# Two-layer macaron block: gated feed-forwards around a four-branch token mixer

A Trainium2 kernel in Tile, and a series of changes to it. Each change is traced through the code, then its result is given.

The kernel runs two layers of feed-forward, mixer and feed-forward on 512 tokens of width 1024, held transposed in eight `xt` tiles of 128 channels. Each fp32 operand of the main matmuls is split into a float32r high part and a low remainder, and TensorE sums three of the four partial products in PSUM, while ScalarE, VectorE and GpSimd do the splits, activations and sums. The mixer's pool, gMLP, convolution and top-k attention branches are Python generators whose instructions `pump` interleaves with the gate matmuls. `boundary` overlaps the last four output blocks of one sublayer, done in two token halves, with the normalisation and first matmuls of the next. Tile derives all semaphores from tile accesses and recycles tagged slots, and `pin` keeps chosen instructions in program order.

## The inputs

The reference program's inputs, by name, type and shape:

~~~text
x: float32 [1, 512, 1024]
ffn1_pre_g: float32 [2, 1024]
ffn1_post_g: float32 [2, 1024]
ffn1_w_gu: float32 [2, 1024, 5632]
ffn1_w_down: float32 [2, 2816, 1024]
mix_pre_g: float32 [2, 1024]
mix_post_g: float32 [2, 1024]
w_in: float32 [2, 1024, 6308]
gm_v_g: float32 [2, 256]
gm_ws: float32 [2, 4, 128, 128]
gm_b: float32 [2, 4, 128]
pool_w: float32 [2, 4, 64, 64]
pool_scale: float32 [2, 256]
conv_dw: float32 [2, 31, 256]
conv_b: float32 [2, 256]
conv_ln_g: float32 [2, 256]
conv_ln_b: float32 [2, 256]
w_branch: float32 [2, 4, 256, 1024]
w_out: float32 [2, 1024, 1024]
ffn2_pre_g: float32 [2, 1024]
ffn2_post_g: float32 [2, 1024]
ffn2_w_gu: float32 [2, 1024, 5632]
ffn2_w_down: float32 [2, 2816, 1024]
rel_bias: float32 [32, 4]
~~~

## The kernel

This version passes the check below.

~~~python
import math
from contextlib import ExitStack
import numpy as np
import concourse.bass as bass
import concourse.tile as tile
from concourse import mybir
from concourse.masks import make_identity
from concourse._compat import with_exitstack
F32 = mybir.dt.float32
F32R = mybir.dt.float32r
I32 = mybir.dt.int32
AF = mybir.ActivationFunctionType
ALU = mybir.AluOpType
AX = mybir.AxisListType
P = 128
N = 512
D = 1024
KD = D // P
DEPTH = 2
F = 2816
NF = F // P
GROUPS = ((0, 8), (8, 15), (15, 22))
C = 256
EPS = 1e-6
BUCKETS = 32
CONV_K = 31
TOPK = 128
NEG = -1e30
FILL = -3e38
GONE = -3.4e38
HALVES = ((0, 256), (256, 512))
FULL = (0, 512)
TAIL = 4
BANKS = ("at", "at", "mm", "mm", "mm", "at")
ACTIVE = 3
CUBIC = 0.375
V_F1PRE, V_F1POST, V_MPRE, V_MPOST, V_F2PRE, V_F2POST = 0, 8, 16, 24, 32, 40
V_PS, V_CB, V_LG, V_LB, V_DW = 48, 50, 52, 54, 56
NV = 118
T_KI, T_QI, T_Q, T_K, T_V, T_P, T_CZ, T_UV, T_G = 0, 1, 2, 4, 6, 8, 10, 14, 18
NT = 50
class Builder:
    def __init__(self, ctx, tc, a):
        self.tc, self.nc, self.a = tc, tc.nc, a
        self.sb = ctx.enter_context(tc.tile_pool(name="sb", bufs=1))
        self.ps = ctx.enter_context(tc.tile_pool(name="ps", bufs=1, space=bass.MemoryType.PSUM))
        self.n = 0
        self.c6 = -1
        self.bg = []
        self.turn = self.tick = self.pe = 0
        self.due = []
        self.pinned = False
        self.wake = {}
        self.consts()
        self.consts2()
    def t(self, shape, dt, tag, bufs):
        self.n += 1
        return self.sb.tile(shape, dt, name=f"{tag}_{self.n}", tag=tag, bufs=bufs)
    def tmp(self, dt=F32, w=N):
        return self.t([P, w], dt, "t", 12)
    def ring(self, dt=F32R):
        return self.t([P, N], dt, "h", 20)
    def pt(self, tag="mm", shape=(P, N)):
        self.n += 1
        return self.ps.tile(list(shape), F32, name=f"{tag}_{self.n}", tag=tag, bufs={"mm": 3, "at": 3, "st": 2}[tag])
    def cyc(self):
        self.c6 = (self.c6 + 1) % 6
        return self.pt(BANKS[self.c6])
    def consts(self):
        nc, sb, a = self.nc, self.sb, self.a
        self.xt = [sb.tile([P, N], F32, name=f"x{k}") for k in range(KD)]
        self.vec = sb.tile([P, DEPTH * NV], F32, name="vec")
        nc.sync.dma_start(self.vec, a["vec"])
    def first(self, sub):
        nc = self.nc
        ws = sub.head_weights()
        ws[0]()
        nc.sync.dma_start(self.xt[0], self.a["x"][:, 0, :])
        ws[1]()
        for k in range(1, KD):
            nc.sync.dma_start(self.xt[k], self.a["x"][:, k, :])
        self.new_x()
        self.split_x(sub.pre, FULL)
        ws[2]()
        ws[3]()
        sub.head(FULL)
        self.pre_sq(FULL)
        sub.ahead_weight(0)
        self.pre_stats(sub)
    def consts2(self):
        nc, sb = self.nc, self.sb
        self.ident = sb.tile([P, P], F32, name="ident")
        make_identity(nc, self.ident)
        self.ones = sb.tile([P, P], F32, name="ones")
        nc.vector.memset(self.ones, 1.0)
    def late_consts(self):
        nc, sb, a = self.nc, self.sb, self.a
        cm = self.cmask = sb.tile([P, P], F32, name="cmask")
        nc.gpsimd.memset(cm, 0.0)
        nc.gpsimd.affine_select(out=cm, in_=cm, pattern=[[-1, P]], compare_op=ALU.is_ge, fill=FILL,
                                base=0, channel_multiplier=1)
        self.inv = sb.tile([P, 2, 16], F32, name="inv")
        nc.sync.dma_start(self.inv, a["inv"])
        rb = sb.tile([BUCKETS, 4], F32, name="rb")
        nc.sync.dma_start(rb, a["rel_bias"])
        self.rb31 = sb.tile([P, 4], F32, name="rb31")
        rbh = a["rel_bias"]
        nc.sync.dma_start(self.rb31, bass.AP(tensor=rbh.tensor, offset=rbh.offset + 31 * 4, ap=[[0, P], [1, 4]]))
        oh = self.t([P, 1024], F32, "raw", 2)
        nc.sync.dma_start(oh[:BUCKETS, :384], a["onehot"])
        pr = self.pt("st")
        nc.tensor.matmul(pr[:4, :384], rb, oh[:BUCKETS, :384], start=True, stop=True)
        rl = self.tmp()
        nc.vector.tensor_copy(rl[:4, :384], pr[:4, :384])
        dr = a["rlin"]
        nc.sync.dma_start(dr, rl[:4, :384])
    def late_consts2(self):
        nc, sb, dr = self.nc, self.sb, self.a["rlin"]
        rev = self.t([P, 4, 256], F32, "raw", 2)
        nc.sync.dma_start(rev, bass.AP(tensor=dr.tensor, offset=dr.offset, ap=[[1, P], [384, 4], [1, 256]]))
        anti = self.tmp(w=P)
        nc.gpsimd.memset(anti, 0.0)
        nc.gpsimd.affine_select(out=anti, in_=anti, pattern=[[1, P]], compare_op=ALU.not_equal, fill=1.0,
                                base=-(P - 1), channel_multiplier=1)
        self.tb = sb.tile([P, 4, 256], F32, name="tb")
        for j in range(2):
            pj = self.pt("st")
            nc.tensor.matmul(pj, anti, rev[:, 2 * j:2 * j + 2, :], start=True, stop=True)
            nc.scalar.activation(self.tb[:, 2 * j:2 * j + 2, :], pj, AF.Copy)
    def v(self, l, off, n=1):
        return self.vec[:, l * NV + off:l * NV + off + n]
    def pump(self, ns):
        self.tick += 1
        while ns > 0:
            ready = [g for g in self.bg[:ACTIVE] if self.wake.get(g, 0) <= self.tick]
            if not ready:
                return
            g = ready[self.turn % len(ready)]
            self.turn += 1
            try:
                v = next(g)
                if isinstance(v, tuple):
                    v, k = v
                    self.wake[g] = self.tick + k
                ns -= max(v, 1)
            except StopIteration:
                self.bg.remove(g)
    def finish(self, gs):
        while any(g in self.bg for g in gs):
            self.pump(1000)
    def weights(self, src, n, ring=False, raw=None, far=False):
        nc = self.nc
        raw = raw or self.t([P, 1024], F32, "raw", 2)
        nc.sync.dma_start(raw[:, :n], src)
        if ring:
            hs, ls = [], []
            for i in range(2):
                h, lo = self.ring(), self.ring()
                r = raw[:, i * N:(i + 1) * N]
                nc.scalar.activation(h, r, AF.Copy)
                nc.gpsimd.tensor_tensor(lo, r, h.bitcast(F32), op=ALU.subtract)
                hs.append(h)
                ls.append(lo)
            return hs, ls
        h = self.t([P, 1024], F32R, "wH", 4)
        lo = self.t([P, 1024], F32R, "wL", 4)
        self.pin(nc.scalar.activation(h[:, :n], raw[:, :n], AF.Copy))
        if far:
            self.pin(nc.scalar.activation(lo[:, :n], raw[:, :n], AF.Copy, scale=-1.0))
            nc.gpsimd.dma_start(lo[:, :n], src, accum_op=ALU.add)
            return h, lo
        self.pin(nc.vector.tensor_tensor(lo[:, :n], raw[:, :n], h.bitcast(F32)[:, :n], op=ALU.subtract))
        return h, lo
    def pin(self, ins):
        if self.pinned:
            self.tc.keep_in_program_order(ins)
    def spare(self, i):
        return self.t([P, 2 * N], F32, "ca", 1) if i == 1 else None
    def split(self, src, h=None, lo=None, cs=FULL, scale=None):
        nc = self.nc
        h = h if h is not None else self.ring()
        lo = lo if lo is not None else self.ring()
        s = slice(*cs)
        if scale is None:
            nc.scalar.activation(h[:, s], src[:, s], AF.Copy)
            nc.vector.tensor_tensor(lo[:, s], src[:, s], h.bitcast(F32)[:, s], op=ALU.subtract)
        else:
            nc.scalar.activation(h[:, s], src[:, s], AF.Copy, scale=scale)
            nc.vector.scalar_tensor_tensor(lo[:, s], src[:, s], scale, h.bitcast(F32)[:, s],
                                           op0=ALU.mult, op1=ALU.subtract)
        return h, lo
    def after(self, ns, fn):
        self.n += 1
        self.due.append((self.pe + ns, self.n, fn))
        self.due.sort()
    def run_due(self, ever=False):
        while self.due and (ever or self.due[0][0] <= self.pe):
            self.due.pop(0)[2]()
    def mm3(self, out, pairs, first=True, last=True):
        self.mm3s([(out, pairs)], first, last)
    def mm3s(self, jobs, first=True, last=True):
        n = len(jobs[0][1])
        order = []
        for ks in (range(n - 1), range(n - 1, n)):
            order += [(k, (o, 0)) for k in ks for o in (0, 1)]
            order += [(k, (0, 1)) for k in ks]
        for i, (k, (a, b)) in enumerate(order):
            self.run_due()
            for out, pairs in jobs:
                w, m = pairs[k]
                self.pe += m[b].shape[-1] / 2.4 + 2.5
                self.nc.tensor.matmul(out, w[a], m[b], start=(first and i == 0), stop=(last and i == 3 * n - 1))
    def pairs(self, w, mv, cs):
        s = slice(*cs)
        def part(t, k):
            return t[k // 4][:, k % 4 * P:(k % 4 + 1) * P] if isinstance(t, list) else t[:, k * P:(k + 1) * P]
        return [((part(w[0], k), part(w[1], k)), (mh[:, s], ml[:, s])) for k, (mh, ml) in enumerate(mv)]
    def gemm(self, out, w, mv, cs=FULL):
        self.mm3(out[:, slice(*cs)], self.pairs(w, mv, cs))
    def gemms(self, outs, ws, mv, cs=FULL, n=2):
        for i in range(0, len(outs), n):
            jobs = [(o[:, slice(*cs)], self.pairs(w, mv, cs)) for o, w in zip(outs[i:i + n], ws[i:i + n])]
            (self.heads if n == TAIL else self.mm3s)(jobs)
    def heads(self, jobs):
        ks = range(KD)
        js = range(len(jobs))
        order = [(j, k, 0, 0) for k in ks for j in js]
        order += [(j, k, 1, 0) for j in js[:-1] for k in ks]
        order += [(j, k, 0, 1) for k in ks for j in js]
        order += [(js[-1], k, 1, 0) for k in ks]
        count = [0] * len(jobs)
        for j, k, a, b in order:
            self.run_due()
            out, pairs = jobs[j]
            w, m = pairs[k]
            count[j] += 1
            self.pe += m[b].shape[-1] / 2.4 + 2.5
            self.nc.tensor.matmul(out, w[a], m[b], start=(count[j] == 1), stop=(count[j] == 3 * KD))
    def rsqrt(self, y, v, exact=False):
        nc = self.nc
        t, h = self.s8(v.shape[-1]), self.s8(v.shape[-1])
        nc.vector.tensor_scalar(y.bitcast(I32), v.bitcast(I32), -0.5, float(0x5f3759df), op0=ALU.mult, op1=ALU.add)
        nc.vector.tensor_tensor(t, y, y, op=ALU.mult)
        nc.vector.scalar_tensor_tensor(t, t, -0.5, v, op0=ALU.mult, op1=ALU.mult)
        nc.vector.scalar_tensor_tensor(y, t, 1.5, y, op0=ALU.add, op1=ALU.mult)
        nc.vector.tensor_tensor(t, y, y, op=ALU.mult)
        nc.vector.tensor_tensor(h, t, v, op=ALU.mult)
        nc.vector.scalar_tensor_tensor(t, h, -10.0 / 3.0, h, op0=ALU.add, op1=ALU.mult)
        nc.vector.scalar_tensor_tensor(y, t, 5.0, y, op0=ALU.add, op1=ALU.mult)
        if exact:
            nc.vector.tensor_scalar(y, y, CUBIC, None, op0=ALU.mult)
    def s8(self, w):
        return self.t([P, 8], F32, "s8", 8)[:, :w]
    def compact(self, tiles, cs):
        c0, c1 = cs[0] // P, cs[1] // P
        ps = self.pt("st")
        for c in range(c0, c1):
            for i, s in enumerate(tiles):
                self.nc.tensor.matmul(ps[:, c - c0:c - c0 + 1], s[:, c * P:(c + 1) * P], self.ones[:, 0:1],
                                      start=(i == 0), stop=(i == len(tiles) - 1))
        return ps[:, :c1 - c0]
    def diag(self, r, cs, f=CUBIC):
        c0, c1 = cs[0] // P, cs[1] // P
        dg = self.tmp()
        for c in range(c0, c1):
            self.nc.vector.tensor_scalar(dg[:, c * P:(c + 1) * P], self.ident, r[:, c - c0:c - c0 + 1], f,
                                         op0=ALU.mult, op1=ALU.mult)
        return dg
    def spread(self, dg, cs):
        ps = self.pt("st")
        s = slice(*cs)
        self.nc.tensor.matmul(ps[:, s], self.ones, dg[:, s], start=True, stop=True)
        return ps
    def split_x(self, g, cs):
        for k in range(KD):
            self.split(self.xt[k], self.xh[k], self.xl[k], cs, scale=self.v(g[0], g[1] + k))
    def new_x(self):
        self.xh = [self.t([P, N], F32R, "xH", 8) for _ in range(KD)]
        self.xl = [self.t([P, N], F32R, "xL", 8) for _ in range(KD)]
    @property
    def xm(self):
        return list(zip(self.xh, self.xl))
    def pre_sq(self, cs):
        if cs[0] == 0:
            self.sqx = self.tmp()
        for k in range(KD):
            self.sq_add(self.sqx, self.xt[k], cs, k == 0, cs == HALVES[0])
    def pre_stats(self, sub):
        nc = self.nc
        rc = self.s8(4)
        self.ep = self.t([P, 4], F32, "rc", 2)
        self.rb_ = self.t([P, N], F32, "rb_", 1)
        ps = self.compact([self.sqx], FULL)
        ms = self.s8(4)
        nc.vector.tensor_scalar(ms, ps, 1.0 / D, EPS, op0=ALU.mult, op1=ALU.add)
        self.rsqrt(rc, ms)
        dg = self.diag(rc, FULL)
        nc.vector.tensor_scalar(self.ep, ms, EPS, None, op0=ALU.mult)
        self.after(5600, lambda: nc.scalar.activation(self.rb_, self.spread(dg, FULL), AF.Copy))
        sub.ahead()
    def post_stats(self, sq, cs, half):
        nc = self.nc
        c0 = cs[0] // P
        ps = self.compact([sq], cs)
        w = ps.shape[-1]
        ms, r = self.s8(w), self.s8(w)
        if half:
            nc.vector.scalar_tensor_tensor(ms, ps, 1.0 / D, self.ep_prev[:, c0:c0 + w], op0=ALU.mult, op1=ALU.add)
        else:
            nc.vector.tensor_scalar(ms, ps, 1.0 / D, EPS, op0=ALU.mult, op1=ALU.add)
        self.rsqrt(r, ms)
        return self.diag(r, cs, CUBIC * (0.5 if half else 1.0))
    def post(self, s, cs, nxt):
        dg = self.post_stats(s.sq, cs, s.half)
        steps = self.post_steps(s, cs, nxt, dg)
        self.after(3400, lambda: self.step(steps))
    def step(self, steps):
        ns = next(steps, None)
        if ns is not None:
            self.after(ns, lambda: self.step(steps))
    def post_steps(self, s, cs, nxt, dg):
        nc = self.nc
        c = slice(*cs)
        first = cs == HALVES[0]
        pb = self.spread(dg, cs)
        if first and nxt:
            self.new_x()
            self.sqx = self.tmp()
        for k in range(KD):
            u = self.tmp()
            nc.vector.scalar_tensor_tensor(u[:, c], s.o[k][:, c], self.v(s.post[0], s.post[1] + k), pb[:, c],
                                           op0=ALU.mult, op1=ALU.mult)
            e = nc.gpsimd if k % 2 and not (first and nxt) else nc.vector
            e.tensor_tensor(self.xt[k][:, c], self.xt[k][:, c], u[:, c], op=ALU.add)
            if nxt is None:
                nc.sync.dma_start(self.a["out"][:, k, c], self.xt[k][:, c])
            else:
                g = self.v(nxt.pre[0], nxt.pre[1] + k)
                nc.scalar.activation(self.xh[k][:, c], self.xt[k][:, c], AF.Copy, scale=g)
            yield 600
        if nxt is None:
            return
        for k in range(KD):
            g = self.v(nxt.pre[0], nxt.pre[1] + k)
            nc.vector.scalar_tensor_tensor(self.xl[k][:, c], self.xt[k][:, c], g, self.xh[k].bitcast(F32)[:, c],
                                           op0=ALU.mult, op1=ALU.subtract)
            yield 0
        for k in range(KD):
            self.sq_add(self.sqx, self.xt[k], cs, k == 0, first)
            yield 0
    def boundary(self, s, nxt):
        lo, hi = HALVES
        s.tail_weights()
        self.pinned = True
        if nxt:
            nxt.head_begin()
        for cs in HALVES:
            for i in range(TAIL):
                s.tail(i, cs)
                if nxt and cs == hi:
                    nxt.head_weight(i + 1)
            if cs == lo:
                self.after(900, lambda: self.post(s, lo, nxt))
        if nxt is None:
            self.post(s, hi, nxt)
            return self.run_due(True)
        self.run_due(True)
        self.after(900, lambda: self.post(s, hi, nxt))
        self.after(3000, lambda: nxt.ahead_weight(0))
        nxt.head(lo)
        self.run_due(True)
        self.pinned = False
        nxt.head(hi)
        self.pre_stats(nxt)
    def sq_add(self, acc, src, cs, first, pool=False):
        nc = self.nc
        s = slice(*cs)
        if first:
            nc.scalar.activation(acc[:, s], src[:, s], AF.Square)
        else:
            q = self.tmp()
            nc.scalar.activation(q[:, s], src[:, s], AF.Square)
            e = nc.gpsimd if pool else nc.vector
            e.tensor_tensor(acc[:, s], acc[:, s], q[:, s], op=ALU.add)
class FFN:
    half = True
    def __init__(self, b, l, name, pre, post):
        self.b, self.l, self.pre, self.post = b, l, (l, pre), (l, post)
        self.wgu, self.wdn = b.a[name + "_w_gu"], b.a[name + "_w_down"]
    def gu_weights(self, f):
        return [self.b.weights(self.wgu[self.l, f, ab], 1024) for ab in range(2)]
    def gu_evac(self, pa, pb):
        b, nc = self.b, self.b.nc
        a1 = b.tmp()
        nc.vector.tensor_tensor(a1, pa, b.rb_, op=ALU.mult)
        nc.scalar.activation(a1, a1, AF.Silu)
        hp = b.tmp()
        nc.vector.tensor_tensor(hp, pb, a1, op=ALU.mult)
        return b.split(hp)
    def head_weights(self):
        self.hw = []
        self.banks()
        return [lambda f=f, ab=ab: self.hw.append(self.b.weights(self.wgu[self.l, f, ab], 1024))
                for f in range(2) for ab in range(2)]
    def banks(self):
        b = self.b
        self.hp = [[b.pt(g) for _ in range(2)] for g in ("at", "mm")]
        b.c6 = -1
    def head_begin(self):
        self.hw = [self.b.weights(self.wgu[self.l, 0, 0], 1024, ring=True)]
    def head_weight(self, i):
        if i < TAIL:
            self.hw.append(self.b.weights(self.wgu[self.l, i // 2, i % 2], 1024, raw=self.b.spare(i), far=True))
        if i == TAIL:
            self.banks()
    def head(self, cs):
        b = self.b
        b.gemms(self.hp[0] + self.hp[1], self.hw, b.xm, cs, 2 if cs == FULL else 4)
    def ahead_weight(self, i):
        self.aw = (self.aw if i else []) + [self.b.weights(self.wgu[self.l, 2, i], 1024)]
    def ahead(self):
        b = self.b
        self.hp.append([b.pt(g) for g in BANKS[4:]])
        self.ahead_weight(1)
        for p, w in zip(self.hp[2], self.aw):
            b.gemm(p, w, b.xm)
    def dn_weights(self, d, f0, f1):
        return self.b.weights(self.wdn[self.l, d, :, f0:f1, :].rearrange("p f c -> p (f c)"), (f1 - f0) * P)
    def rest(self):
        b, nc = self.b, self.b.nc
        b.ep_prev = b.ep
        self.o = [None] * KD
        for gi, (f0, f1) in enumerate(GROUPS):
            if gi and self is b.subs[0]:
                b.late_consts() if gi == 1 else b.late_consts2()
            nxt = b.subs[min(b.subs.index(self) + 1, len(b.subs) - 1)]
            if gi == 1 and isinstance(nxt, Mix):
                nxt.params()
            hm = []
            for f in range(f0, f1):
                if f < 3:
                    pa, pb = self.hp[f]
                else:
                    wa, wb = self.gu_weights(f)
                    pa, pb = b.cyc(), b.cyc()
                    b.gemm(pa, wa, b.xm)
                    b.gemm(pb, wb, b.xm)
                hm.append(self.gu_evac(pa, pb))
            self.hm, self.g = hm, (f0, f1)
            last = gi == len(GROUPS) - 1
            if last:
                self.sq = b.tmp()
            for d in range(KD - TAIL if last else KD):
                w = self.dn_weights(d, f0, f1)
                p = b.cyc()
                b.gemm(p, w, hm)
                if gi == 0:
                    self.o[d] = b.t([P, N], F32, "y", 8)
                    nc.scalar.activation(self.o[d], p, AF.Copy)
                else:
                    nc.vector.tensor_tensor(self.o[d], p, self.o[d], op=ALU.add)
                if last:
                    b.sq_add(self.sq, self.o[d], FULL, d == 0)
    def tail_weights(self):
        b = self.b
        ds = range(KD - TAIL, KD)
        self.tw = [self.dn_weights(d, *self.g) for d in ds]
        self.tp = [b.pt(BANKS[2 + i]) for i in range(TAIL)]
    def tail(self, i, cs):
        b, nc = self.b, self.b.nc
        s, d = slice(*cs), KD - TAIL + i
        b.gemm(self.tp[i], self.tw[i], self.hm, cs)
        nc.vector.tensor_tensor(self.o[d][:, s], self.tp[i][:, s], self.o[d][:, s], op=ALU.add)
        b.sq_add(self.sq, self.o[d], cs, False, cs == HALVES[1] and i < TAIL - 1)
class Mix:
    half = False
    def __init__(self, b, l):
        self.b, self.l, self.pre, self.post = b, l, (l, V_MPRE), (l, V_MPOST)
    def w(self, i, raw=None, far=False):
        return self.b.weights(self.b.a["w_in"][self.l, i], 1024, raw=raw, far=far)
    def head_begin(self):
        self.hw = [self.b.weights(self.b.a["w_in"][self.l, 0], 1024, ring=True)]
    def head_weight(self, i):
        b = self.b
        if i < TAIL:
            self.hw.append(self.w(i, b.spare(i), True))
        if i == TAIL:
            self.hp = [b.pt(g) for g in ("at", "at", "mm", "mm")]
            b.c6 = -1
    def head(self, cs):
        b = self.b
        b.gemms(self.hp, self.hw, b.xm, cs, 4)
    def ahead_weight(self, i):
        self.aw = (self.aw if i else []) + [self.w(4 + i)]
    def ahead(self):
        b = self.b
        self.ahead_weight(1)
        for w in self.aw:
            self.hp.append(b.pt(BANKS[len(self.hp)]))
            b.gemm(self.hp[-1], w, b.xm)
    def params(self):
        b, nc, l, a = self.b, self.b.nc, self.l, self.b.a
        raw = b.t([P, 1024], F32, "raw", 2)
        nc.sync.dma_start(raw[:, :512], a["gm_ws"][l])
        nc.gpsimd.affine_select(out=raw[:, :512], in_=raw[:, :512], pattern=[[0, 4], [1, P]],
                                compare_op=ALU.is_ge, fill=0.0, base=0, channel_multiplier=-1)
        self.wsh = b.t([P, 512], F32R, "wsh", 1)
        self.wsl = b.t([P, 512], F32R, "wsl", 1)
        b.split(raw, self.wsh, self.wsl)
        self.gmb = b.t([P, 2, P], F32, "gmb", 1)
        g = a["gm_b"]
        for j in range(2):
            nc.sync.dma_start(self.gmb[64 * j:64 * j + 64],
                              bass.AP(tensor=g.tensor, offset=g.offset + (l * 4 + j) * P,
                                      ap=[[0, 64], [2 * P, 2], [1, P]]))
        self.vg = b.t([P, C], F32, "vg", 1)
        g = a["gm_v_g"]
        nc.sync.dma_start(self.vg, bass.AP(tensor=g.tensor, offset=g.offset + l * C, ap=[[0, P], [1, C]]))
        raw = b.t([P, 1024], F32, "raw", 2)
        nc.sync.dma_start(raw[:, :256], a["pool_w"][l])
        self.pwh = b.t([P, 256], F32R, "pwh", 1)
        self.pwl = b.t([P, 256], F32R, "pwl", 1)
        b.split(raw, self.pwh, self.pwl, (0, 256))
        self.ln2 = b.t([P, 4], F32, "ln2", 1)
        nc.vector.tensor_scalar(self.ln2, b.v(l, V_LG, 4), 0.5, None, op0=ALU.mult)
    def col(self, i):
        b = self.b
        if i < 6:
            return self.hp[i]
        w = self.w(i, far=True)
        p = b.pt()
        b.gemm(p, w, b.xm)
        return p
    def norm(self, i, out=None, scale=None):
        b, nc = self.b, self.b.nc
        p = self.col(i)
        if i >= T_P:
            b.pump(4000)
        z = b.tmp() if out is None else out
        if scale is None:
            nc.vector.tensor_tensor(z, p, b.rb_, op=ALU.mult)
        else:
            nc.vector.scalar_tensor_tensor(z, p, scale, b.rb_, op0=ALU.mult, op1=ALU.mult)
        return z
    def rest(self):
        b, nc, l = self.b, self.b.nc, self.l
        z = self.norm(T_KI)
        kih, kil = b.ring(), b.ring()
        nc.scalar.activation(kih[0:96], z[0:96], AF.Copy)
        nc.scalar.activation(kih[96:128], z[0:32], AF.Copy)
        khf = kih.bitcast(F32)
        nc.vector.tensor_tensor(kil[0:96], z[0:96], khf[0:96], op=ALU.subtract)
        nc.vector.tensor_tensor(kil[96:128], z[0:32], khf[0:32], op=ALU.subtract)
        pw = b.pt("at")
        for c in range(4):
            nc.tensor.transpose(pw[:, c * 32:(c + 1) * 32], z[96:128, c * P:(c + 1) * P], b.ident[96:128, 96:128])
        self.wi = b.t([P, 4, 4], F32, "wi", 1)
        nc.scalar.activation(self.wi, pw[:, :P].rearrange("p (c k) -> p c k", k=32)[:, :, 0:4], AF.Copy, scale=0.5)
        self.ki = (kih, kil)
        self.qi = b.split(self.norm(T_QI))
        self.q = [b.split(self.norm(T_Q + j, scale=0.125)) for j in range(2)]
        self.k = [b.split(self.norm(T_K + j)) for j in range(2)]
        sc, zv = {}, []
        for j, i in enumerate((3, 2)):
            sc[i] = self.scores(i)
            zv.append(self.norm(T_V + j))
        sc[1] = self.scores(1)
        zp = [self.norm(T_P)]
        self.vv = []
        for cp in range(2):
            pv = b.pt("at")
            for c in range(2):
                for j in range(2):
                    nc.tensor.transpose(pv[:, c * 256 + j * P:c * 256 + (j + 1) * P],
                                        zv[j][:, (2 * cp + c) * P:(2 * cp + c + 1) * P], b.ident)
            h, lo = b.t([P, N], F32R, "av", 4), b.t([P, N], F32R, "av", 4)
            b.split(pv, h, lo)
            self.vv.append((h, lo))
        self.busy = False
        attn = [self.attention(i, sc.get(i)) for i in range(4)]
        self.b2 = [(b.ring(), b.ring()) for _ in range(2)]
        b.bg += attn
        pool = [self.pool(zp + [self.norm(T_P + 1)])]
        b.bg[:0] = pool
        self.hpad = []
        for j in range(2):
            zg = self.norm(T_CZ + 2 + j)
            nc.scalar.activation(zg, zg, AF.Tanh, scale=0.5)
            za = self.norm(T_CZ + j, scale=0.5)
            hp = b.t([P, N + CONV_K - 1], F32, "cv", 2)
            nc.gpsimd.memset(hp[:, 0:CONV_K - 1], 0.0)
            nc.vector.scalar_tensor_tensor(hp[:, CONV_K - 1:], zg, 1.0, za, op0=ALU.add, op1=ALU.mult)
            self.hpad.append(hp)
        conv = [self.conv()]
        b.bg[:0] = conv
        zv = [self.norm(T_UV + 2 + j) for j in range(2)]
        u = []
        for j in range(2):
            z = self.norm(T_UV + j)
            nc.scalar.activation(z, z, AF.Gelu_apprx_tanh)
            u.append(z)
        gmlp = [self.gmlp(zv, u)]
        b.bg[:0] = gmlp
        self.y = [None] * KD
        self.ym = []
        b.finish(pool)
        self.gates(1, self.b1, 5000)
        b.finish(gmlp)
        self.gates(0, self.b0, 5000)
        b.finish(conv)
        self.gates(3, self.b3, 5000)
        b.finish(attn)
        self.gates(2, self.b2, 5000)
        self.o = [None] * KD
        self.sq = b.tmp()
        for d0 in range(0, KD - TAIL, 2):
            ds = range(d0, d0 + 2)
            w = [b.weights(b.a["w_out"][l, d], 1024, far=True) for d in ds]
            p = [b.cyc() for d in ds]
            b.gemms(p, w, self.ym)
            for i, d in enumerate(ds):
                self.o[d] = b.t([P, N], F32, "y", 8)
                nc.scalar.activation(self.o[d], p[i], AF.Copy)
                b.sq_add(self.sq, self.o[d], FULL, d == 0)
    def tail_weights(self):
        b = self.b
        ds = range(KD - TAIL, KD)
        self.tw = [b.weights(b.a["w_out"][self.l, d], 1024) for d in ds]
        self.tp = [b.pt(BANKS[2 + i]) for i in range(TAIL)]
        for d in ds:
            self.o[d] = b.t([P, N], F32, "y", 8)
    def tail(self, i, cs):
        b, nc = self.b, self.b.nc
        s, d = slice(*cs), KD - TAIL + i
        b.gemm(self.tp[i], self.tw[i], self.ym, cs)
        nc.scalar.activation(self.o[d][:, s], self.tp[i][:, s], AF.Copy)
        b.sq_add(self.sq, self.o[d], cs, False, cs == HALVES[1] and i < TAIL - 1)
    def gates(self, n, br, ns):
        b, nc, l = self.b, self.b.nc, self.l
        for d in range(KD):
            if d % 4 == 0:
                w = b.weights(b.a["w_branch"][l, n, d // 4], 1024, far=True)
            pz = self.col(T_G + n * KD + d)
            th = b.tmp()
            nc.vector.tensor_tensor(th, pz, b.rb_, op=ALU.mult)
            nc.scalar.activation(th, th, AF.Tanh, scale=0.5)
            pp = b.pt()
            c = (d % 4) * P
            b.mm3(pp, [((w[0][:, k * 512 + c:k * 512 + c + P], w[1][:, k * 512 + c:k * 512 + c + P]), br[k])
                       for k in range(2)])
            if self.y[d] is None:
                self.y[d] = b.t([P, N], F32, "y", 8)
                nc.vector.scalar_tensor_tensor(self.y[d], th, 1.0, pp, op0=ALU.add, op1=ALU.mult)
            else:
                nc.vector.scalar_tensor_tensor(th, th, 1.0, pp, op0=ALU.add, op1=ALU.mult)
                e = nc.vector if n == 2 else nc.gpsimd
                e.tensor_tensor(self.y[d], self.y[d], th, op=ALU.add)
            if n == 2:
                self.ym.append(b.split(self.y[d], scale=0.5))
            b.pump(ns)
    def pool(self, zs):
        b, nc, l = self.b, self.b.nc, self.l
        self.b1 = []
        for j, z in enumerate(zs):
            s = z
            for e in range(2 if j == 0 else 4):
                sh = 1 << e
                s2 = b.tmp()
                nc.gpsimd.tensor_copy(s2[:, :sh], s[:, :sh])
                nc.gpsimd.tensor_tensor(s2[:, sh:], s[:, sh:], s[:, :N - sh], op=ALU.add)
                if e == 2 * j:
                    lo = s2
                s = s2
            yield 0, 1
            for r, (src, wd) in enumerate(((lo, 2 << (2 * j)), (s, 4 << (2 * j)))):
                q = slice(64 * r, 64 * r + 64)
                nc.vector.tensor_tensor(src[q, :16], src[q, :16], b.inv[q, j, :], op=ALU.mult)
                nc.vector.tensor_tensor(z[q, :16], src[q, :16], z[q, :16], op=ALU.subtract)
                nc.vector.scalar_tensor_tensor(z[q, 16:], src[q, 16:], 1.0 / wd, z[q, 16:],
                                               op0=ALU.mult, op1=ALU.subtract)
            dm = b.split(z, b.tmp(F32R), b.tmp(F32R))
            yield 2000, 1
            p = b.pt("st")
            c = slice(j * P, (j + 1) * P)
            b.mm3(p, [((self.pwh[:, c], self.pwl[:, c]), dm)])
            self.b1.append(b.split(p, scale=b.v(l, V_PS + j)))
            yield 700
    def gmlp(self, zv, u):
        b, nc, l = self.b, self.b.nc, self.l
        ssq = b.s8(4)
        vt = []
        junk = b.tmp()
        yield 0, 1
        for cp in range(2):
            pv = b.pt("st")
            for c in range(2):
                for j in range(2):
                    nc.tensor.transpose(pv[:, c * 256 + j * P:c * 256 + (j + 1) * P],
                                        zv[j][:, (2 * cp + c) * P:(2 * cp + c + 1) * P], b.ident)
            g = b.tmp()
            nc.scalar.activation(g, pv, AF.Gelu_apprx_tanh)
            for c in range(2):
                nc.scalar.activation(junk[:, :C], g[:, c * C:(c + 1) * C], AF.Square,
                                     accum_out=ssq[:, 2 * cp + c:2 * cp + c + 1])
            vt.append(g)
        yield 0, 1
        ms, r = b.s8(4), b.s8(4)
        nc.vector.tensor_scalar(ms, ssq, 1.0 / C, EPS, op0=ALU.mult, op1=ALU.add)
        b.rsqrt(r, ms, True)
        yield 1000
        vn = []
        for cp in range(2):
            for c in range(2):
                s = slice(c * C, (c + 1) * C)
                nc.vector.scalar_tensor_tensor(vt[cp][:, s], vt[cp][:, s], r[:, 2 * cp + c:2 * cp + c + 1], self.vg,
                                               op0=ALU.mult, op1=ALU.mult)
            vn.append(b.split(vt[cp], b.t([P, N], F32R, "y", 8), b.t([P, N], F32R, "y", 8)))
            yield 1400
        yield 0, 1
        self.b0 = []
        for pr in range(2):
            mx = b.tmp()
            for cp in range(2):
                p = b.pt("st")
                w = slice(pr * 256, pr * 256 + 256)
                for c in range(2):
                    vs = slice(c * C + pr * P, c * C + pr * P + P)
                    b.mm3(p[:, c * 256:(c + 1) * 256],
                          [((vn[cp][0][:, vs], vn[cp][1][:, vs]), (self.wsh[:, w], self.wsl[:, w]))])
                for j in range(2):
                    q = slice(64 * j, 64 * j + 64)
                    nc.vector.tensor_tensor(
                        mx[q, cp * 256:(cp + 1) * 256].rearrange("p (c t) -> p c t", c=2),
                        p[q].rearrange("p (c g t) -> p c g t", c=2, g=2)[:, :, j, :],
                        self.gmb[q, pr:pr + 1, :].to_broadcast([64, 2, P]), op=ALU.add)
            nc.vector.tensor_tensor(mx, mx, u[pr], op=ALU.mult)
            self.b0.append(b.split(mx))
            yield 2600, 1
    def conv(self):
        b, nc, l = self.b, self.b.nc, self.l
        acc = []
        ca = b.t([P, 2 * N], F32, "ca", 1)
        for j in range(2):
            a = ca[:, j * N:(j + 1) * N]
            hp = self.hpad[j]
            dw = lambda t: b.v(l, V_DW + t * 2 + j)
            nc.vector.tensor_scalar(a, hp[:, 0:N], dw(0), b.v(l, V_CB + j), op0=ALU.mult, op1=ALU.add)
            yield 450
            for t in range(1, CONV_K):
                nc.vector.scalar_tensor_tensor(a, hp[:, t:t + N], dw(t), a, op0=ALU.mult, op1=ALU.add)
                if t % 2 == 0:
                    yield 1360
            acc.append(a)
        both = b.tmp()
        nc.gpsimd.tensor_tensor(both, acc[0], acc[1], op=ALU.add)
        yield 0, 1
        ps = b.compact([both], FULL)
        mu = b.s8(4)
        nc.vector.tensor_scalar(mu, ps, 1.0 / C, None, op0=ALU.mult)
        dg = b.diag(mu, FULL, 1.0)
        yield 500, 1
        pb = b.spread(dg, FULL)
        sq = []
        for j in range(2):
            nc.vector.tensor_tensor(acc[j], acc[j], pb, op=ALU.subtract)
            q = b.tmp()
            nc.scalar.activation(q, acc[j], AF.Square)
            sq.append(q)
        nc.gpsimd.tensor_tensor(sq[0], sq[0], sq[1], op=ALU.add)
        yield 1200, 1
        ps = b.compact([sq[0]], FULL)
        ms, r = b.s8(4), b.s8(4)
        nc.vector.tensor_scalar(ms, ps, 1.0 / C, EPS, op0=ALU.mult, op1=ALU.add)
        b.rsqrt(r, ms)
        dg = b.diag(r, FULL)
        yield 1500, 1
        pb = b.spread(dg, FULL)
        self.b3 = []
        for j in range(2):
            nc.vector.tensor_tensor(acc[j], acc[j], pb, op=ALU.mult)
            nc.vector.tensor_scalar(acc[j], acc[j], self.ln2[:, j:j + 1], self.ln2[:, 2 + j:3 + j],
                                    op0=ALU.mult, op1=ALU.add)
            th = b.tmp()
            nc.scalar.activation(th, acc[j], AF.Tanh)
            nc.vector.scalar_tensor_tensor(th, th, 1.0, acc[j], op0=ALU.add, op1=ALU.mult)
            self.b3.append(b.split(th))
            yield 2300
    def scores(self, i):
        b, nc = self.b, self.b.nc
        W = (i + 1) * P
        blk = slice(i * P, (i + 1) * P)
        sc = b.t([P, W], F32, f"sc{i}", 1)
        ps = [b.pt(g) for g in ("at", "at", "at", "st")]
        rows = [slice(32 * h, 32 * h + 32) for h in range(4)]
        b.mm3s([(p[:, :W], [((self.qi[0][r, blk], self.qi[1][r, blk]), (self.ki[0][r, :W], self.ki[1][r, :W]))])
                for p, r in zip(ps, rows)])
        for h, p in enumerate(ps):
            rel = b.tmp()
            nc.scalar.activation(rel[:, :W], p[:, :W], AF.Relu, scale=32 ** -0.5)
            wi = self.wi[:, i, h:h + 1]
            if h == 0:
                nc.vector.tensor_scalar(sc[:, :W], rel[:, :W], wi, None, op0=ALU.mult)
            else:
                nc.vector.scalar_tensor_tensor(sc[:, :W], rel[:, :W], wi, sc[:, :W], op0=ALU.mult, op1=ALU.add)
        nc.vector.tensor_tensor(sc[:, W - P:W], sc[:, W - P:W], b.cmask, op=ALU.add)
        return sc
    def attention(self, i, sc):
        b, nc = self.b, self.b.nc
        W = (i + 1) * P
        blk = slice(i * P, (i + 1) * P)
        pen = b.cmask
        if i:
            pen = sc
            for r in range(TOPK // 8):
                m8 = b.t([P, 8], F32, "m8", 2)
                nc.vector.max(m8, sc[:, :W])
                nc.vector.match_replace(out=sc[:, :W], in_to_replace=m8, in_values=sc[:, :W], imm_value=GONE)
                yield 2 * (60 + W * 1.06)
            nc.vector.tensor_scalar(sc[:, :W], sc[:, :W], GONE, NEG, op0=ALU.not_equal, op1=ALU.mult)
        while self.busy:
            yield 0, 1
        self.busy = True
        near = min(256, W)
        for pr in range(2):
            pm = []
            rows = [slice(64 * j, 64 * j + 64) for j in range(2)]
            ps = [b.pt("at") for _ in rows]
            b.mm3s([(p[:, :W], [((self.q[pr][0][r, blk], self.q[pr][1][r, blk]),
                                 (self.k[pr][0][r, :W], self.k[pr][1][r, :W]))]) for p, r in zip(ps, rows)])
            for j, p in enumerate(ps):
                h = 2 * pr + j
                base = b.tmp()
                nc.gpsimd.tensor_tensor(base[:, W - near:W], pen[:, W - near:W], b.tb[:, h, 256 - near:], op=ALU.add)
                if W > near:
                    nc.scalar.activation(base[:, :W - near], pen[:, :W - near], AF.Identity, bias=b.rb31[:, h:h + 1])
                nc.vector.tensor_tensor(base[:, :W], p[:, :W], base[:, :W], op=ALU.add)
                mx, sm = b.s8(1), b.s8(1)
                nc.vector.tensor_reduce(mx, base[:, :W], axis=AX.X, op=ALU.max, negate=True)
                nc.scalar.activation(base[:, :W], base[:, :W], AF.Exp, bias=mx, accum_out=sm)
                nc.vector.reciprocal(sm, sm)
                nc.scalar.activation(base[:, :W], base[:, :W], AF.Copy, scale=sm)
                pm.append(base)
                yield 300 + 2.1 * W
            yield 0, 1
            po = b.pt("at")
            for c0 in range(0, i + 1, 2):
                n = min(2, i + 1 - c0)
                p = b.pt("at")
                for c in range(n):
                    for j in range(2):
                        nc.tensor.transpose(p[:, c * 256 + j * P:c * 256 + (j + 1) * P],
                                            pm[j][:, (c0 + c) * P:(c0 + c + 1) * P], b.ident)
                th, tl = b.tmp(F32R), b.tmp(F32R)
                b.split(p, th, tl, (0, n * 256))
                yield 60 + n * 270, 1
                pairs = []
                vh, vl = self.vv[c0 // 2]
                for c in range(n):
                    vs = slice(c * 256 + pr * P, c * 256 + pr * P + P)
                    cs = slice(c * 256, c * 256 + 256)
                    pairs.append(((vh[:, vs], vl[:, vs]), (th[:, cs], tl[:, cs])))
                b.mm3(po[:, :256], pairs, c0 == 0, c0 + 2 > i)
            oh, ol = self.b2[pr]
            for j in range(2):
                q = slice(64 * j, 64 * j + 64)
                nc.scalar.activation(oh[q, blk], po[q, j * P:(j + 1) * P], AF.Copy)
                nc.vector.tensor_tensor(ol[q, blk], po[q, j * P:(j + 1) * P], oh.bitcast(F32)[q, blk],
                                        op=ALU.subtract)
            yield 400
        self.busy = False
@with_exitstack
def body(ctx: ExitStack, tc: tile.TileContext, a):
    b = Builder(ctx, tc, a)
    subs = b.subs = []
    for l in range(DEPTH):
        subs += [FFN(b, l, "ffn1", V_F1PRE, V_F1POST), Mix(b, l), FFN(b, l, "ffn2", V_F2PRE, V_F2POST)]
    b.first(subs[0])
    for s, nxt in zip(subs, subs[1:] + [None]):
        s.rest()
        b.boundary(s, nxt)
def _buckets():
    n = np.arange(-127, 257)[::-1][1:]
    n = np.maximum(255 - np.arange(384), 0).astype(np.int32)
    large = 16 + (np.log(np.maximum(n, 1).astype(np.float32) / np.float32(16)) / np.float32(math.log(128 / 16))
                  * np.float32(16)).astype(np.int32)
    return np.where(n < 16, n, np.minimum(large, 31))
def _layout(x, ffn1_pre_g, ffn1_post_g, ffn1_w_gu, ffn1_w_down, mix_pre_g, mix_post_g, w_in,
            gm_v_g, gm_ws, gm_b, pool_w, pool_scale, conv_dw, conv_b, conv_ln_g, conv_ln_b,
            w_branch, w_out, ffn2_pre_g, ffn2_post_g, ffn2_w_gu, ffn2_w_down, rel_bias):
    L = DEPTH
    o = {}
    o["x"] = x[0].reshape(N, KD, P).transpose(2, 1, 0)
    def cols(v, n):
        return v.reshape(L, n, P).transpose(2, 0, 1)
    o["vec"] = np.concatenate(
        [cols(v, KD) for v in (ffn1_pre_g, ffn1_post_g, mix_pre_g, mix_post_g, ffn2_pre_g, ffn2_post_g)]
        + [cols(v, 2) for v in (pool_scale, conv_b, conv_ln_g, conv_ln_b)] + [cols(conv_dw, 2 * CONV_K)],
        axis=2).reshape(P, L * NV)
    for nm, gu, dn in (("ffn1", ffn1_w_gu, ffn1_w_down), ("ffn2", ffn2_w_gu, ffn2_w_down)):
        o[nm + "_w_gu"] = gu.reshape(L, KD, P, 2, NF, P).transpose(0, 4, 3, 2, 1, 5).reshape(L, NF, 2, P, D)
        o[nm + "_w_down"] = dn.reshape(L, NF, P, KD, P).transpose(0, 3, 2, 1, 4)
    uv, pz, qz, kz, vz, qi, ki, wi, cz, gz = np.split(
        w_in, np.cumsum([512, 256, 256, 256, 256, 128, 32, 4, 512]), axis=2)
    pad = np.zeros((L, D, 28), w_in.dtype)
    wr = np.concatenate([ki, ki, ki, wi, pad, qi, qz, kz, vz, pz, cz, uv, gz], axis=2)
    o["w_in"] = wr.reshape(L, KD, P, NT, P).transpose(0, 3, 2, 1, 4).reshape(L, NT, P, D)
    o["w_branch"] = w_branch.reshape(L, 4, 2, P, 2, 512).transpose(0, 1, 4, 3, 2, 5).reshape(L, 4, 2, P, 1024)
    o["w_out"] = w_out.reshape(L, KD, P, KD, P).transpose(0, 3, 2, 1, 4).reshape(L, KD, P, D)
    o["gm_v_g"] = gm_v_g
    o["gm_b"] = gm_b
    o["gm_ws"] = gm_ws.transpose(0, 3, 1, 2).reshape(L, P, 512)
    pw = np.zeros((L, 2, 2, 64, 2, 64), pool_w.dtype)
    for r in range(2):
        pw[:, :, r, :, r, :] = pool_w.reshape(L, 2, 2, 64, 64)[:, :, r]
    o["pool_w"] = pw.reshape(L, 2, P, P).transpose(0, 2, 1, 3).reshape(L, P, 256)
    o["rel_bias"] = rel_bias
    o["onehot"] = (_buckets()[None, :] == np.arange(BUCKETS)[:, None]).astype(np.float32)
    inv = np.zeros((P, 2, 16), np.float32)
    for g, w in enumerate((2, 4, 8, 16)):
        inv[(g % 2) * 64:(g % 2) * 64 + 64, g // 2] = 1.0 / np.minimum(np.arange(1, 17), w)
    o["inv"] = inv
    return {k: np.ascontiguousarray(v) for k, v in o.items()}
def kernel(**inputs):
    import concourse.bacc as bacc
    from concourse.bass_utils import run_bass_kernel_spmd
    arrays = _layout(**{k: np.asarray(v) for k, v in inputs.items()})
    nc = bacc.Bacc("TRN2", target_bir_lowering=False, num_devices=1)
    arrays = {f"in_{k}_dram": v for k, v in arrays.items()}
    a = {k[3:-5]: nc.dram_tensor(k, v.shape, mybir.dt.from_np(v.dtype), kind="ExternalInput").ap()
         for k, v in arrays.items()}
    a["out"] = nc.dram_tensor("out_0_dram", (P, KD, N), F32, kind="ExternalOutput").ap()
    a["rlin"] = nc.dram_tensor("rlin", (4, 384), F32, kind="Internal").ap()
    with tile.TileContext(nc) as tc:
        body(tc, a)
    r = run_bass_kernel_spmd(nc, [arrays], core_ids=[0])
    got = r.results[0]["out_0_dram"]
    return np.ascontiguousarray(got.transpose(2, 1, 0).reshape(1, N, D))
~~~

## The check

Each version is built for the chip and then run in the instruction-level simulator with its race detector on. The run must end, and the outputs must be finite and agree with the reference within bounds. A version can fail by a data race (a PSUM bank conflict among them), a semaphore race, a deadlock, NaN or inf, wrong values, a read of memory that it has not written, or a refusal by the build. The simulator fills memory that was never written with NaN and refuses most reads of bytes that still belong to an earlier tile. Tile gives a tile its slot at its first write; tiles of one tag take their slots in the order in which the code first writes them, while other ready work may be reordered; a deadlock over slots is found when the kernel is built.

## Change 1, to the kernel above

~~~diff
--- before.py
+++ after.py
@@ -148,28 +148,35 @@
     def finish(self, gs):
         while any(g in self.bg for g in gs):
             self.pump(1000)
+    def raw(self):
+        return self.t([P, N], F32, "raw", 3)
     def weights(self, src, n, ring=False, raw=None, far=False):
         nc = self.nc
-        raw = raw or self.t([P, 1024], F32, "raw", 2)
-        nc.sync.dma_start(raw[:, :n], src)
+        cs = [slice(c, min(c + N, n)) for c in range(0, n, N)]
         if ring:
-            hs, ls = [], []
-            for i in range(2):
-                h, lo = self.ring(), self.ring()
-                r = raw[:, i * N:(i + 1) * N]
-                nc.scalar.activation(h, r, AF.Copy)
-                nc.gpsimd.tensor_tensor(lo, r, h.bitcast(F32), op=ALU.subtract)
-                hs.append(h)
-                ls.append(lo)
+            hs, ls = [self.ring() for _ in cs], [self.ring() for _ in cs]
+        else:
+            h = self.t([P, 1024], F32R, "wH", 4)
+            lo = self.t([P, 1024], F32R, "wL", 5)
+            hs, ls = [h[:, c] for c in cs], [lo[:, c] for c in cs]
+        if raw is not None:
+            nc.sync.dma_start(raw[:, :n], src)
+        for c, hc, lc in zip(cs, hs, ls):
+            r = raw[:, c] if raw is not None else self.raw()[:, :c.stop - c.start]
+            if raw is None:
+                nc.sync.dma_start(r, src[:, c])
+            self.pin(nc.scalar.activation(hc, r, AF.Copy))
+            if ring or far:
+                continue
+            self.pin(nc.vector.tensor_tensor(lc, r, hc.bitcast(F32), op=ALU.subtract))
+        if ring:
+            for c, hc, lc in zip(cs, hs, ls):
+                nc.scalar.activation(lc, hc.bitcast(F32), AF.Copy, scale=-1.0)
+                nc.gpsimd.dma_start(lc, src[:, c], accum_op=ALU.add)
             return hs, ls
-        h = self.t([P, 1024], F32R, "wH", 4)
-        lo = self.t([P, 1024], F32R, "wL", 4)
-        self.pin(nc.scalar.activation(h[:, :n], raw[:, :n], AF.Copy))
         if far:
-            self.pin(nc.scalar.activation(lo[:, :n], raw[:, :n], AF.Copy, scale=-1.0))
+            self.pin(nc.scalar.activation(lo[:, :n], h.bitcast(F32)[:, :n], AF.Copy, scale=-1.0))
             nc.gpsimd.dma_start(lo[:, :n], src, accum_op=ALU.add)
-            return h, lo
-        self.pin(nc.vector.tensor_tensor(lo[:, :n], raw[:, :n], h.bitcast(F32)[:, :n], op=ALU.subtract))
         return h, lo
     def pin(self, ins):
         if self.pinned:
~~~

The change splits each weight load that is not handed a `raw` tile into 512-column `raw` tiles through a new helper with three buffers, gives `wL` a fifth buffer, and forms the ring low parts by accumulating DMA. Two things are to be checked: whether the remaining 1024-wide two-buffer `raw` requests and the enlarged `wL` fit the tag and SBUF together, and whether each `lo` half is written in full before any matmul reads it.

`first` calls `ws[0]()`, so `weights` reaches `self.raw()` before any other line asks for the tag, and `return self.t([P, N], F32, "raw", 3)` enters `raw` with three buffers. Tiles of one tag share one set of slots, so the tag has one count. Four requests still say two: `oh`, `rev` and both `raw` tiles of `params`. In `rest` of `subs[0]`, at `gi == 1`, `b.late_consts()` stands before `nxt.params()`, and `late_consts2` comes at `gi == 2`. So `oh = self.t([P, 1024], F32, "raw", 2)` is the first request to contradict the three.

Space is a second fault. Those requests keep a `raw` slot at 4,096 bytes per partition; three of them beside five `wL` slots bring the pool to 218,976 bytes, against the about 208 KiB of the Trainium skill's page "SBUF — State Buffer". Addresses are given after tracing, so the count is met first.

Each low half gets a subtraction, or a negated copy and an accumulating DMA, over its whole slice. The build stops at `oh`.

Verdict: the build refuses it.

Result: the version was refused by the build.

~~~text
AssertionError: In a pool, same tags must have the same bufs, align_bytes and offset, but bufs 2 != 3 or align_bytes 32 != 32 or offset None != None for raw
  line 886, in body: s.rest()
  line 442, in rest: b.late_consts() if gi == 1 else b.late_consts2()
  line 109, in late_consts: oh = self.t([P, 1024], F32, "raw", 2)
  line 58, in t: return self.sb.tile(shape, dt, name=f"{tag}_{self.n}", tag=tag, bufs=bufs)
~~~

## Change 2, to the kernel above

~~~diff
--- before.py
+++ after.py
@@ -106,7 +106,7 @@
         self.rb31 = sb.tile([P, 4], F32, name="rb31")
         rbh = a["rel_bias"]
         nc.sync.dma_start(self.rb31, bass.AP(tensor=rbh.tensor, offset=rbh.offset + 31 * 4, ap=[[0, P], [1, 4]]))
-        oh = self.t([P, 1024], F32, "raw", 2)
+        oh = self.raw()
         nc.sync.dma_start(oh[:BUCKETS, :384], a["onehot"])
         pr = self.pt("st")
         nc.tensor.matmul(pr[:4, :384], rb, oh[:BUCKETS, :384], start=True, stop=True)
@@ -116,8 +116,11 @@
         nc.sync.dma_start(dr, rl[:4, :384])
     def late_consts2(self):
         nc, sb, dr = self.nc, self.sb, self.a["rlin"]
-        rev = self.t([P, 4, 256], F32, "raw", 2)
-        nc.sync.dma_start(rev, bass.AP(tensor=dr.tensor, offset=dr.offset, ap=[[1, P], [384, 4], [1, 256]]))
+        rev = [self.raw() for _ in range(2)]
+        for j, r in enumerate(rev):
+            nc.sync.dma_start(r.rearrange("p (h k) -> p h k", h=2),
+                              bass.AP(tensor=dr.tensor, offset=dr.offset + 2 * j * 384,
+                                      ap=[[1, P], [384, 2], [1, 256]]))
         anti = self.tmp(w=P)
         nc.gpsimd.memset(anti, 0.0)
         nc.gpsimd.affine_select(out=anti, in_=anti, pattern=[[1, P]], compare_op=ALU.not_equal, fill=1.0,
@@ -125,7 +128,7 @@
         self.tb = sb.tile([P, 4, 256], F32, name="tb")
         for j in range(2):
             pj = self.pt("st")
-            nc.tensor.matmul(pj, anti, rev[:, 2 * j:2 * j + 2, :], start=True, stop=True)
+            nc.tensor.matmul(pj, anti, rev[j], start=True, stop=True)
             nc.scalar.activation(self.tb[:, 2 * j:2 * j + 2, :], pj, AF.Copy)
     def v(self, l, off, n=1):
         return self.vec[:, l * NV + off:l * NV + off + n]
@@ -148,28 +151,35 @@
     def finish(self, gs):
         while any(g in self.bg for g in gs):
             self.pump(1000)
+    def raw(self):
+        return self.t([P, N], F32, "raw", 3)
     def weights(self, src, n, ring=False, raw=None, far=False):
         nc = self.nc
-        raw = raw or self.t([P, 1024], F32, "raw", 2)
-        nc.sync.dma_start(raw[:, :n], src)
+        cs = [slice(c, min(c + N, n)) for c in range(0, n, N)]
         if ring:
-            hs, ls = [], []
-            for i in range(2):
-                h, lo = self.ring(), self.ring()
-                r = raw[:, i * N:(i + 1) * N]
-                nc.scalar.activation(h, r, AF.Copy)
-                nc.gpsimd.tensor_tensor(lo, r, h.bitcast(F32), op=ALU.subtract)
-                hs.append(h)
-                ls.append(lo)
+            hs, ls = [self.ring() for _ in cs], [self.ring() for _ in cs]
+        else:
+            h = self.t([P, 1024], F32R, "wH", 4)
+            lo = self.t([P, 1024], F32R, "wL", 5)
+            hs, ls = [h[:, c] for c in cs], [lo[:, c] for c in cs]
+        if raw is not None:
+            nc.sync.dma_start(raw[:, :n], src)
+        for c, hc, lc in zip(cs, hs, ls):
+            r = raw[:, c] if raw is not None else self.raw()[:, :c.stop - c.start]
+            if raw is None:
+                nc.sync.dma_start(r, src[:, c])
+            self.pin(nc.scalar.activation(hc, r, AF.Copy))
+            if ring or far:
+                continue
+            self.pin(nc.vector.tensor_tensor(lc, r, hc.bitcast(F32), op=ALU.subtract))
+        if ring:
+            for c, hc, lc in zip(cs, hs, ls):
+                nc.scalar.activation(lc, hc.bitcast(F32), AF.Copy, scale=-1.0)
+                nc.gpsimd.dma_start(lc, src[:, c], accum_op=ALU.add)
             return hs, ls
-        h = self.t([P, 1024], F32R, "wH", 4)
-        lo = self.t([P, 1024], F32R, "wL", 4)
-        self.pin(nc.scalar.activation(h[:, :n], raw[:, :n], AF.Copy))
         if far:
-            self.pin(nc.scalar.activation(lo[:, :n], raw[:, :n], AF.Copy, scale=-1.0))
+            self.pin(nc.scalar.activation(lo[:, :n], h.bitcast(F32)[:, :n], AF.Copy, scale=-1.0))
             nc.gpsimd.dma_start(lo[:, :n], src, accum_op=ALU.add)
-            return h, lo
-        self.pin(nc.vector.tensor_tensor(lo[:, :n], raw[:, :n], h.bitcast(F32)[:, :n], op=ALU.subtract))
         return h, lo
     def pin(self, ins):
         if self.pinned:
@@ -500,7 +510,7 @@
             b.gemm(self.hp[-1], w, b.xm)
     def params(self):
         b, nc, l, a = self.b, self.b.nc, self.l, self.b.a
-        raw = b.t([P, 1024], F32, "raw", 2)
+        raw = b.raw()
         nc.sync.dma_start(raw[:, :512], a["gm_ws"][l])
         nc.gpsimd.affine_select(out=raw[:, :512], in_=raw[:, :512], pattern=[[0, 4], [1, P]],
                                 compare_op=ALU.is_ge, fill=0.0, base=0, channel_multiplier=-1)
@@ -516,7 +526,7 @@
         self.vg = b.t([P, C], F32, "vg", 1)
         g = a["gm_v_g"]
         nc.sync.dma_start(self.vg, bass.AP(tensor=g.tensor, offset=g.offset + l * C, ap=[[0, P], [1, C]]))
-        raw = b.t([P, 1024], F32, "raw", 2)
+        raw = b.raw()
         nc.sync.dma_start(raw[:, :256], a["pool_w"][l])
         self.pwh = b.t([P, 256], F32R, "pwh", 1)
         self.pwl = b.t([P, 256], F32R, "pwl", 1)
@@ -587,9 +597,8 @@
             zg = self.norm(T_CZ + 2 + j)
             nc.scalar.activation(zg, zg, AF.Tanh, scale=0.5)
             za = self.norm(T_CZ + j, scale=0.5)
-            hp = b.t([P, N + CONV_K - 1], F32, "cv", 2)
-            nc.gpsimd.memset(hp[:, 0:CONV_K - 1], 0.0)
-            nc.vector.scalar_tensor_tensor(hp[:, CONV_K - 1:], zg, 1.0, za, op0=ALU.add, op1=ALU.mult)
+            hp = b.t([P, N], F32, "cv", 2)
+            nc.vector.scalar_tensor_tensor(hp, zg, 1.0, za, op0=ALU.add, op1=ALU.mult)
             self.hpad.append(hp)
         conv = [self.conv()]
         b.bg[:0] = conv
@@ -744,11 +753,12 @@
             a = ca[:, j * N:(j + 1) * N]
             hp = self.hpad[j]
             dw = lambda t: b.v(l, V_DW + t * 2 + j)
-            nc.vector.tensor_scalar(a, hp[:, 0:N], dw(0), b.v(l, V_CB + j), op0=ALU.mult, op1=ALU.add)
+            nc.vector.tensor_scalar(a, hp, dw(CONV_K - 1), b.v(l, V_CB + j), op0=ALU.mult, op1=ALU.add)
             yield 450
-            for t in range(1, CONV_K):
-                nc.vector.scalar_tensor_tensor(a, hp[:, t:t + N], dw(t), a, op0=ALU.mult, op1=ALU.add)
-                if t % 2 == 0:
+            for s in range(1, CONV_K):
+                nc.vector.scalar_tensor_tensor(a[:, s:], hp[:, :N - s], dw(CONV_K - 1 - s), a[:, s:],
+                                               op0=ALU.mult, op1=ALU.add)
+                if s % 2 == 0:
                     yield 1360
             acc.append(a)
         both = b.tmp()
~~~

The change moves every `raw` user to 512-column tiles, gives `wL` a fifth buffer, forms ring low parts by accumulating DMA, and drops the zero padding of `cv`. Two things are to be checked: whether three `raw` slots suffice for all tiles live at once in `late_consts2`, `params` and `weights`, and whether the shifted slices in `conv` pair every tap with its causal input column.

`late_consts` writes one `raw` tile. `late_consts2` writes two, and `rev[j]` is last read by its own `nc.tensor.matmul(pj, anti, rev[j], start=True, stop=True)`; the offset `2 * j * 384` gives it heads 2j and 2j+1. In `params`, `b.split(raw, self.wsh, self.wsl)` is the last reader of the first tile and precedes the second. A `weights` call writes at most two, read by `nc.scalar.activation(hc, r, AF.Copy)` and, on the plain path, the subtraction; ring and far low parts read the high part instead. At most two tiles must be live together, and a fourth tile waits only for readers written before it, so three slots suffice.

In `conv`, `a[:, s:]` adds `hp[:, :N - s]` times `dw(CONV_K - 1 - s)`, so column n receives input column n - s with tap 30 - s. The opening `tensor_scalar` is s = 0 and fills all 512 columns with tap 30 and the bias. The loop adds s = 1 to 30, making 31 taps. Columns below s receive nothing, which is what zero history contributes.

Verdict: it passes the check.

Result: the version passed the check.

## Change 3, on top of change 2

~~~diff
--- before.py
+++ after.py
@@ -486,14 +486,14 @@
     half = False
     def __init__(self, b, l):
         self.b, self.l, self.pre, self.post = b, l, (l, V_MPRE), (l, V_MPOST)
-    def w(self, i, raw=None, far=False):
-        return self.b.weights(self.b.a["w_in"][self.l, i], 1024, raw=raw, far=far)
+    def w(self, i, far=False):
+        return self.b.weights(self.b.a["w_in"][self.l, i], 1024, far=far)
     def head_begin(self):
-        self.hw = [self.b.weights(self.b.a["w_in"][self.l, 0], 1024, ring=True)]
+        self.hw = [self.b.weights(self.b.a["w_in"][self.l, 0], 1024, ring=True, far=True)]
     def head_weight(self, i):
         b = self.b
         if i < TAIL:
-            self.hw.append(self.w(i, b.spare(i), True))
+            self.hw.append(self.w(i, True))
         if i == TAIL:
             self.hp = [b.pt(g) for g in ("at", "at", "mm", "mm")]
             b.c6 = -1
~~~

The change makes the `Mix` head weights load through the `raw` tag alone, without the spare `ca` tile, and passes `far=True` with `ring=True` in `head_begin`. Two things are to be checked: whether the `raw` slots are released in an order that the pinned instructions of `boundary` allow, and whether `weights` called with both flags writes every ring high and low tile that `heads` reads.

Under `self.pinned`, `head_begin` writes two `raw` tiles and `head_weight(1)` to `head_weight(3)` write six. Each has one reader, the pinned `nc.scalar.activation(hc, r, AF.Copy)`, since the far low part is made from `h` and the ring one from `hc`. When all three slots are held, the DMA into one tile waits for the reader of an earlier tile in the code. That reader needs its own DMA and a high slot. The four `wH` slots hold `self.tw`, and `head_weight(i + 1)` is written after `s.tail(i, cs)` of the high half, the last read of `tw[i]`. Every wait points to an earlier line, so program order can always be followed.

With both flags, `if ring or far: continue` skips only the subtraction, after each `hc` is written. The `if ring:` block then writes each `lc` as the negated `hc`, adds `src[:, c]` by DMA, and returns before `if far:` is reached. `cs` is 0:512 and 512:1024, giving two high and two low tiles. `part` reads four 128-column blocks from each, all of them written.

Verdict: it passes the check.

Result: the version passed the check.

## Change 4, on top of change 2

~~~diff
--- before.py
+++ after.py
@@ -597,8 +597,9 @@
             zg = self.norm(T_CZ + 2 + j)
             nc.scalar.activation(zg, zg, AF.Tanh, scale=0.5)
             za = self.norm(T_CZ + j, scale=0.5)
-            hp = b.t([P, N], F32, "cv", 2)
-            nc.vector.scalar_tensor_tensor(hp, zg, 1.0, za, op0=ALU.add, op1=ALU.mult)
+            hp = b.t([P, N + CONV_K - 1], F32, "cv", 2)
+            nc.gpsimd.memset(hp[:, 0:CONV_K - 1], 0.0)
+            nc.vector.scalar_tensor_tensor(hp[:, CONV_K - 1:], zg, 1.0, za, op0=ALU.add, op1=ALU.mult)
             self.hpad.append(hp)
         conv = [self.conv()]
         b.bg[:0] = conv
@@ -753,12 +754,11 @@
             a = ca[:, j * N:(j + 1) * N]
             hp = self.hpad[j]
             dw = lambda t: b.v(l, V_DW + t * 2 + j)
-            nc.vector.tensor_scalar(a, hp, dw(CONV_K - 1), b.v(l, V_CB + j), op0=ALU.mult, op1=ALU.add)
+            nc.vector.tensor_scalar(a, hp[:, 0:N], dw(0), b.v(l, V_CB + j), op0=ALU.mult, op1=ALU.add)
             yield 450
-            for s in range(1, CONV_K):
-                nc.vector.scalar_tensor_tensor(a[:, s:], hp[:, :N - s], dw(CONV_K - 1 - s), a[:, s:],
-                                               op0=ALU.mult, op1=ALU.add)
-                if s % 2 == 0:
+            for t in range(1, CONV_K):
+                nc.vector.scalar_tensor_tensor(a, hp[:, t:t + N], dw(t), a, op0=ALU.mult, op1=ALU.add)
+                if t % 2 == 0:
                     yield 1360
             acc.append(a)
         both = b.tmp()
~~~

The change restores the zero-padded `cv` tile of `N + CONV_K - 1` columns and lets `conv` apply each tap to a shifted full-width window. Two things are to be checked: whether the two wider `cv` tiles fit in SBUF beside the five `wL` buffers and the rest of the pool, and whether `hp[:, t:t + N]` reads only columns that the memset and the gating write have filled.

A `cv` tile has 542 columns, 2,168 bytes per partition, padded to 2,176, and two take 4,352. Five `wL` slots take 20,480, four `wH` 16,384, three `raw` 6,144, `h` 40,960, `t` 24,576, and `xH`, `xL`, `y` and the eight `xt` tiles 16,384 each. `av` takes 8,192; `ca`, `tb`, and `wsh` with `wsl`, 4,096 each; the three score tiles 4,608. With the remaining small tiles the pool comes to 212,832 bytes. The page "SBUF — State Buffer" of the Trainium skill leaves about 208 KiB usable, so the tiles just fit, with next to nothing to spare.

The memset fills columns 0 to 29 of `hp`, and `hp[:, CONV_K - 1:]` fills 30 to 541 from the 512 columns of `zg` and `za`. `hp[:, t:t + N]` starts at 0 for the first tap and ends at 541 for t = 30, so each read stays inside the two writes, which Tile orders before it. Column n + t holds input n + t - 30, so tap 30 meets the current token and earlier taps meet older ones or zeros.

Verdict: it passes the check.

Result: the version passed the check.

## Change 5, to the kernel above

~~~diff
--- before.py
+++ after.py
@@ -74,25 +74,31 @@
     def first(self, sub):
         nc = self.nc
         ws = sub.head_weights()
-        ws[0]()
-        nc.sync.dma_start(self.xt[0], self.a["x"][:, 0, :])
-        ws[1]()
-        for k in range(1, KD):
+        self.spin(10)
+        self.new_x()
+        for k in range(KD):
+            if k < 2:
+                ws[k](0)
+            elif k < 4:
+                ws[k - 2](1)
             nc.sync.dma_start(self.xt[k], self.a["x"][:, k, :])
-        self.new_x()
-        self.split_x(sub.pre, FULL)
+            self.split(self.xt[k], self.xh[k], self.xl[k], FULL, scale=self.v(sub.pre[0], sub.pre[1] + k))
         ws[2]()
         ws[3]()
         sub.head(FULL)
         self.pre_sq(FULL)
         sub.ahead_weight(0)
         self.pre_stats(sub)
+    def spin(self, n):
+        ps = self.pt("st")
+        for _ in range(n):
+            self.nc.tensor.matmul(ps[:, :P], self.ones, self.ones, start=True, stop=True)
     def consts2(self):
         nc, sb = self.nc, self.sb
+        self.ones = sb.tile([P, P], F32, name="ones")
+        nc.vector.memset(self.ones, 1.0)
         self.ident = sb.tile([P, P], F32, name="ident")
         make_identity(nc, self.ident)
-        self.ones = sb.tile([P, P], F32, name="ones")
-        nc.vector.memset(self.ones, 1.0)
     def late_consts(self):
         nc, sb, a = self.nc, self.sb, self.a
         cm = self.cmask = sb.tile([P, P], F32, name="cmask")
~~~

The change adds warm-up matmuls in `spin`, moves the `ones` memset first, and interleaves weight loads, passed an argument, with the loads and splits of `xt` in `first`. Two things are to be checked: whether the arguments given to the `ws` lambdas leave `self.hw` in the order that `self.hp` expects, and whether every `wH` and `wL` tile requested before `sub.head(FULL)` can obtain a slot.

The defaults of `ws[0]` and `ws[1]` are f = 0 with ab = 0 and 1, and a positional argument replaces `f`. The loop calls `ws[0](0)`, `ws[1](0)`, `ws[0](1)` and `ws[1](1)`, appending (0,0), (0,1), (1,0) and (1,1). `ws[2]()` and `ws[3]()` append (1,0) and (1,1) again, making six entries. `gemms` steps over `len(outs)`, which is four, and zips `ws[0:2]` and then `ws[2:4]`. So `self.hp[0]` gets f = 0, `self.hp[1]` gets f = 1, and the last two entries reach no matmul.

Six `wH` and six `wL` tiles meet four slots each, so the fifth load waits for `self.hw[0]`, last read in `sub.head(FULL)`, a later line. The matmuls for `self.hp[0]` there need `hw[0]`, `hw[1]`, `xh` and `xl`, all written before `ws[2]()`. `pinned` is False, so nothing holds those matmuls behind the waiting activation. They run as ready work and release two slots of each tag, which the fifth and sixth loads take. `spin` needs one `st` bank and `ones`, set in `consts2`.

Verdict: it passes the check.

Result: the version passed the check.
